# A change to a kernel

A Trainium2 kernel in raw Bass. Each change is traced through the code before it is run; then its result is given, and at the end why.

## The inputs

From the reference program:

~~~python
D_MODEL = 2048
BATCH = 1
SEQ = 256
DEPTH = 1
CHUNK = 64
Q_BLOCK = 128
MIX_WIDTH = D_MODEL
EPS = 1e-6
MLA_HEADS = 8
MLA_Q_LORA = 512
MLA_KV_LORA = 256
MLA_NOPE = 128
MLA_ROPE = 64
MLA_V = 128
ROPE_BASE = 10000.0
SB_HEADS = 8
SB_DIM = 64
FOX_HEADS = 8
FOX_DIM = 64
IN_SIZES = (MLA_Q_LORA, MLA_KV_LORA, MLA_ROPE, 3 * SB_HEADS * SB_DIM, 3 * FOX_HEADS * FOX_DIM, FOX_HEADS)
IN_WIDTH = MLA_Q_LORA + MLA_KV_LORA + MLA_ROPE + 3 * SB_HEADS * SB_DIM + 3 * FOX_HEADS * FOX_DIM + FOX_HEADS
OUT_SIZES = (MLA_HEADS * MLA_V, SB_HEADS * SB_DIM, FOX_HEADS * FOX_DIM)
D_FF = 4 * D_MODEL
kernel_name = 'hybrid_mla_stickbreak_fox_block'
_drawn_inputs = setup_inputs
def setup_inputs(seed: int = 0) -> dict:
    key = jax.random.key(seed)
    ks = jax.random.split(key, 20)
    n = jax.random.normal
    f32 = jnp.float32
    L, D = DEPTH, D_MODEL
    return {
        'x': n(ks[0], (BATCH, SEQ, D), f32),
        'c': n(ks[1], (BATCH, D), f32),
        'w_ada': n(ks[2], (L, D, 6 * D), f32) * (0.5 * D ** -0.5),
        'b_ada': n(ks[3], (L, 6 * D), f32) * 0.01,
        'norm_mix': 1.0 + 0.02 * n(ks[4], (L, D), f32),
        'w_in': n(ks[5], (L, D, IN_WIDTH), f32) * D ** -0.5,
        'q_norm': 1.0 + 0.02 * n(ks[6], (L, MLA_Q_LORA), f32),
        'w_uq': n(ks[7], (L, MLA_Q_LORA, MLA_HEADS * (MLA_NOPE + MLA_ROPE)), f32) * MLA_Q_LORA ** -0.5,
        'kv_norm': 1.0 + 0.02 * n(ks[8], (L, MLA_KV_LORA), f32),
        'w_ukv': n(ks[9], (L, MLA_KV_LORA, MLA_HEADS * (MLA_NOPE + MLA_V)), f32) * MLA_KV_LORA ** -0.5,
        'b_forget': 0.1 * n(ks[10], (L, FOX_HEADS), f32),
        'out_norm': 1.0 + 0.02 * n(ks[11], (L, MIX_WIDTH), f32),
        'w_out': n(ks[12], (L, MIX_WIDTH, D), f32) * MIX_WIDTH ** -0.5,
        'norm_ffn': 1.0 + 0.02 * n(ks[13], (L, D), f32),
        'w_ff1': n(ks[14], (L, D, D_FF), f32) * D ** -0.5,
        'w_ff2': n(ks[15], (L, D_FF, D), f32) * D_FF ** -0.5,
        'final_norm': 1.0 + 0.02 * n(ks[16], (D,), f32),
    }
def setup_inputs(seed=0):
    import zlib
    import numpy as np
    out = dict(_drawn_inputs(seed))
    spreads = {}
    factors = {'b_ada': 2.997,
     'norm_mix': 8.0,
     'q_norm': 8.0,
     'kv_norm': 8.0,
     'b_forget': 8.0,
     'out_norm': 21.845,
     'norm_ffn': 16.76,
     'final_norm': 24.563}
    for name, (base, spread) in spreads.items():
        noise = np.random.default_rng([zlib.crc32(name.encode()), seed]).standard_normal(out[name].shape)
        drawn = base * np.exp(spread * noise) if base else spread * noise
        out[name] = __import__('jax').numpy.asarray(drawn.astype(out[name].dtype))
    for name, factor in factors.items():
        out[name] = (out[name] * factor).astype(out[name].dtype)
    return out
~~~

## The kernel

This version passes the check below. Parts that the changes do not touch are left out, as marked.

~~~python
from contextlib import ExitStack
import numpy as np
import concourse.bass as bass
from concourse import mybir
P = 128
D, S, FF = 2048, 256, 8192
EPS = 1e-6
KT = D // P
H, QL, KVL, NOPE, ROPE, VD = 8, 512, 256, 128, 64, 128
DH = 64
CHUNK, ROPE_BASE = 64, 10000.0
MASKED = -1e30
# ... lines 13 to 21 stand in the diff
LAT_ENDS = [1, 3, 5, 6, 7, 8, 9]
U_OUT = (D // BW) * (KT // UK)
HALF = FF // 2 // P
U_FF1 = (FF // 2 // BW) * (KT // UK)
U_FF2 = (D // BW) * (HALF // UK)
B_LAT = U_IN
B_OUT = B_LAT + U_LAT
B_FF = B_OUT + U_OUT
UNITS = B_FF + 2 * (U_FF1 + U_FF2)
ADA = 4
SH_A, SC_A, G_A, SH_M, SC_M, G_M = range(6)
PARTS = (1, 1, 2, 2, 2)
PART_AT = (0, 1, 2, 4, 6, 8)
BLOCKS = 8
V_BLOCKS = (4, 7)
A_GA, A_SHM, A_SCM, A_GM, A_END = 64, 96, 128, 160, 192
A_EARLY = 18
A_X, A_OUT = A_GA + A_EARLY, A_GA + A_EARLY + 48
WIDE = 7
A_WIDE = A_GA - A_GA % WIDE
# ... lines 42 to 51 left out
def ada_slot(a):
    return a % WIDE if a < A_WIDE else (a - A_WIDE) % ADA
def ada_round(a):
    return a // WIDE + 1 if a < A_WIDE else A_WIDE // WIDE + (a - A_WIDE) // ADA + 1
def ada_before(a):
    return a - WIDE if a < A_WIDE + ADA else a - ADA
# ... lines 58 to 71 left out
K_ROT, K_COS, K_SIN, K_TRI, K_NEG, K_SEL, K_BF = np.cumsum([0, P, S, S, P, P, H]).tolist()
# ... lines 73 to 76 left out
AT_SB, AT_FX, AT_ML = 0, H, 2 * H
LAT_OF = ((0, 1), (2, 3), (4, 5), (6,), (7,), (8,), (9,))
# ... lines 79 to 81 left out
OUT_K = (0, 1, 0, 1, 2, 3, 2, 3, 4, 5, 6, 7, 4, 5, 6, 7) + 2 * tuple(range(8))
OUT_ENDS = (12, 16, 24, 32)
def ada_at(t):
    if t < H:
        return range(A_X + 7 * t // 2, A_X + 7 * (t + 1) // 2)
    at = lambda i: A_X + 28 + 20 * min(15, i) // 15
    return range(at(t - H), at(t - H + 1))
def ada_out(j):
    at = lambda i: A_OUT + (A_GM - A_OUT) * min(25, max(0, i - 4)) // 25
    return range(at(j), at(j + 1))
T_CQ, T_CKV, T_KR, T_F = 0, 4, 6, 7
def hybrid_block(nc, xt_in, cols_in, consts_in, w_ada, weights, out):
    ctx = ExitStack()
    with ctx:
        def sb(name, shape, dt=F32, at=ctx):
# ... lines 97 to 105 stand in the diff
        tmp = sb("tmp", [P, 4, S])
        tmp2 = sb("tmp2", [P, 4, S])
        cols = sb("cols", [P, C_END])
        mod = sb("mod", [P, 6, KT])
        c_act = sb("c_act", [P, KT])
        gain = sb("gain", [P, KT])
        plus_one = sb("plus_one", [P, 2 * KT])
        half_sum = sb("half_sum", [P, 2])
        part_sum = sb("part_sum", [P, 6 * KT])
        rstd = sb("rstd", [P, 2, S])
        small = sb("small", [P, KT])
        row = sb("row", [P, 2, HEADS])
        hss = sb("hss", [P, 2, HEADS])
        hy = sb("hy", [P, 2, HEADS])
        ht = sb("ht", [P, 2, HEADS])
        mx = sb("mx", [P, SOFT, 2])
        with ExitStack() as r:
# ... lines 123 to 130 left out
        with ExitStack() as r:
            pT = sb("pT", [P, 8, S], F32, r)
            with ExitStack() as v:
                qk = sb("qk", [P, 16, S], F32, v)
            oT = sb("oT", [P, 8, 2, S], F32R, r)
            v_sb = sb("v_sb", [P, 2, BW], F32, r)
            v_fx = sb("v_fx", [P, 2, BW], F32, r)
            consts = sb("consts", [P, K_END + 56], F32, r)
            with ExitStack() as v:
                xn = sb("xn", [P, KT, S], F32, v)
            o_tok = sb("o_tok", [P, 2, D], F32, r)
            with ExitStack() as v:
                lat = sb("lat", [P, 6, 2, S], F32R, v)
            with ExitStack() as v:
                ada_more = sb("ada_more", [P, WIDE - ADA, D // 2], F32, v)
                pt = sb("pt", [P, 2, 3 * P], F32, v)
                el = sb("el", [P, 2, 3 * P], F32, v)
                sp = sb("sp", [P, 2, 3 * P], F32, v)
        act = sb("act", [P, HALF, 2, S], F32R)
        ssq = sb("ssq", [P, 4, S])
        sq = sb("sq", [P, 4, S])
        squares = (tmp, tmp2, sq, qk[:, 0:4, :])
        rope_raw = tmp
        ones = cols[:, C_ONE:C_ONE + P]
        ident = cols[:, C_ID:C_ID + P]
        y0 = el[:, :, 0:S]
        fx, fl = tmp2[0:H, 3, :], tmp2[0:H, 2, :]
        packed = consts[:, K_BF:K_END].bitcast(BF16)
        ident16, mask_sb, mask_fox, mask_mla = (packed[:, n * P:(n + 1) * P] for n in range(4))
        def scratch(t):
            return t[:, :, :].rearrange("p a b -> p (a b)")
        probs = [scratch(tmp)[:, i * 384:i * 384 + 384] for i in range(2)]
# ... lines 163 to 169 stand in the diff
        unit_used = sem("unit_used")
        psum_ready = sem("psum_ready")
        psum_free = sem("psum_free")
        ada_done = sem("ada_done")
        silu_step = sem("silu_step")
        c_spread, c_kept = sem("c_spread"), sem("c_kept")
        xn_first, xn_rest = sem("xn_first"), sem("xn_rest")
        t_done = sem("t_done")
        lat_summed = sem("lat_summed")
        one_added = sem("one_added")
        gain_ready = sem("gain_ready")
        zeroed = sem("zeroed")
        x_new = sem("x_new")
        sq_done = sem("sq_done")
        ssq_done = sem("ssq_done")
# ... lines 185 to 223 left out
        def lo_ready(u):
            return (lo_pool, u + 1) if u < B_FF else (lo_vec, u - B_FF + 1)
# ... lines 226 to 237 left out
        def ada_room(a):
            slot = ada_slot(a)
            return ada[:, slot, :] if slot < ADA else ada_more[:, slot - ADA, :]
        def scaled(n):
            return n - 16 if n >= R_FFN else n - 8
        def z_bank(i):
            return ps[1][:, i % 3, :]
        def score_bank(j):
            return (ps[1][:, 0, :], ps[1][:, 1, :], ps[0][:, 0, :])[j % 3]
        def out_group(j):
            return j // 4 if j < H else 2 + (j - H) // 2
        def group_bank(g):
            return ps[1][:, 2 + g % 2, :]
        def soft_place(j):
            return AT_FX + j
        def late_bank(pair):
            return ps[0][:, 1, :] if pair < 4 else ps[0][:, pair % 2, :]
# ... lines 255 to 263 stand in the diff
                if a >= WIDE:
                    sp.wait_ge(ada_done, ada_before(a) + 1)
                sp.dma_start(ada_room(a), w_ada[a, :, :]).then_inc(ada_full[ada_slot(a)], 16)
            sp.dma_start(cols[:, :], cols_in).then_inc(ld_cols, 16)
            load_ada(0)
# ... lines 269 to 306 stand in the diff
                sp.wait_ge(result_ready, 4 * j + 4)
                src = (tmp, tmp2, sq, ssq)[j]
                sp.dma_start(out[:, 4 * j * S:(4 * j + 4) * S], scratch(src)).then_inc(ld_out, 16)
# ... lines 310 to 321 stand in the diff
                    sc.wait_ge(ssq_done, added)
                sc.activation(sq[:, :, :], xT[:, blk:blk + 4, :], ACT.Square).then_inc(sq_done, 1)
            def square_tiles(blocks, added):
                sc.wait_ge(ssq_done, added)
                for n in range(4):
                    sc.wait_ge(x_new, 4 * blocks - 3 + n)
                    sc.activation(sq[:, n, :], xT[:, KT - 4 + n, :], ACT.Square).then_inc(sq_done, 1)
            def rough(n, halves=1):
                sc.wait_ge(mean_done, n)
                sc.activation(y0[:, 0:halves, :], rstd[:, 0:halves, :], ACT.Ln).then_inc(ln_step, 1)
                sc.wait_ge(ln_step, n)
                sc.activation(y0[:, 0:halves, :], y0[:, 0:halves, :], ACT.Exp, scale=-0.5).then_inc(root_done, 1)
            def mix_operand(j):
                sc.wait_ge(gain_ready, j + 1)
                sc.wait_ge(*((xn_first, j + 1) if j < 2 else (xn_rest, j // 2)))
# ... lines 337 to 340 left out
                for k in range(2):
                    ins = sc.activation(tmp[:, 2 * (j % 2) + k, :], xn[:, 2 * j + k, :], ACT.Identity,
                                        bias=mod[:, SH_A, 2 * j + k:2 * j + k + 1],
                                        scale=gain[:, 2 * j + k:2 * j + k + 1])
                ins.then_inc(t_done, 1)
                sc.wait_ge(t_done, j + 1)
                sc.activation(hT[:, 2 * j:2 * j + 2, 0, :], tmp[:, 2 * (j % 2):2 * (j % 2) + 2, :],
                              ACT.Copy).then_inc(op_hi, 1)
            def operand_hi(n, dst, bias):
                sc.wait_ge(t_ready, scaled(n) + 1)
                t = tmp[:, 2 * (n % 2):2 * (n % 2) + 2, :]
                if bias is None:
                    sc.activation(dst[:, :, 0, :], t, ACT.Copy).then_inc(op_hi, 1)
                else:
                    sc.activation(dst[:, 0, 0, :], t[:, 0, :], ACT.Identity, bias=bias[:, 0:1])
                    sc.activation(dst[:, 1, 0, :], t[:, 1, :], ACT.Identity, bias=bias[:, 1:2]).then_inc(op_hi, 1)
            sc.preload_act_table_set("natural_log_exp_and_others")
            sc.wait_ge(ld_cols, 16)
            sc.activation(c_act[:, :], cols[:, C_C:C_C + KT], ACT.Exp, scale=-1.0).then_inc(silu_step, 1)
# ... lines 360 to 375 stand in the diff
                        sc.activation(part_dest(b), part_psum(b, in_use(0, b)), ACT.Copy).then_inc(part_done, 1)
                        sc.wait_ge(part_done, b + 1)
                        sc.sem_inc(psum_free, 1)
                        if b == 5:
                            mix_operand(1)
                    elif p + 1 < len(PARTS):
                        if b == 4:
                            mix_operand(PART_AT[p + 1])
                        if b == (6 if n == 1 else 7):
                            mix_operand(PART_AT[p + 2] - 1)
                    elif b == 3:
                        sc.wait_ge(part_done, 8 * p + 2)
                        sc.activation(sq[:, :, :], pT[:, T_CQ:T_CQ + 4, :], ACT.Square).then_inc(sq_done, 1)
                        sc.activation(tmp2[:, 0:2, :], pT[:, T_CKV:T_CKV + 2, :], ACT.Square).then_inc(sq_done, 1)
                    elif b == 4:
# ... lines 391 to 397 left out
                        sc.activation(qk[:, 0:4, :], qk[:, 0:4, :], ACT.Copy, scale=DH ** -0.5).then_inc(q_scaled, 1)
# ... lines 399 to 404 left out
                    elif b == 7:
                        sc.wait_ge(part_done, 8 * p + 6)
                        sc.activation(qk[:, 8:12, :], qk[:, 8:12, :], ACT.Copy, scale=DH ** -0.5).then_inc(q_scaled, 1)
            dests = [q_nope[:, 0:4, :], q_nope[:, 4:8, :], rope_raw[:, :, :], k_nope[:, 0:4, :],
                     k_nope[:, 4:8, :], v_mla[:, :, 0:BW], v_mla[:, :, BW:2 * BW]]
            def read_latent(n):
                sc.wait_ge(unit_used, B_LAT + LAT_OF[n][-1] + 1)
                src = latents if n >= 5 else quarters(latents)
                sc.activation(dests[n], src, ACT.Copy, scale=(NOPE + ROPE) ** -0.5 if n < 3 else 1.0)\
# ... lines 414 to 440 left out
            def copy_pt(j):
                sc.wait_ge(probs_turned, j + 1)
                sc.wait_ge(out_ready, H - 1 + j)
                sc.activation(pt[:, j % 2, :], score_bank(j)[:, 0:3 * P], ACT.Copy).then_inc(probs_copied, 1)
            def square_outputs(n):
# ... lines 446 to 451 left out
                sc.activation(scratch(tmp2).rearrange("p (q c) -> p q c", q=2), o_tok[:, :, c:c + BW],
# ... lines 453 to 456 left out
                sc.wait_ge(head_ln, 2 * n + 1)
                sc.activation(hy[:, :, at:at + count], hy[:, :, at:at + count], ACT.Exp, scale=-0.5).then_inc(head_ln, 1)
            def out_hi(pair):
                sc.wait_ge(out_turned, pair + 1)
                for k in range(2):
                    kt = (2 * pair + k + 8) % KT
                    dst = oT[:, kt - 8, 0, :] if pair < 4 else hT[:, kt, 0, :]
                    ins = sc.activation(dst, late_bank(pair)[:, k * S:(k + 1) * S], ACT.Copy,
                                        scale=cols[:, C_OUT + kt:C_OUT + kt + 1])
                ins.then_inc(op_hi, 1)
            for t in range(STEPS):
                if 1 <= t < H:
                    read_latent(t - 1)
                if t < H:
# ... lines 471 to 477 stand in the diff
                    sc.wait_ge(forget_step, 6)
                    sc.activation(foxG[32:32 + H, :], foxA[0:H, :], ACT.Copy, scale=-1.0).then_inc(neg_f_ready, 1)
                if 0 <= t - H - 1 < SOFT:
                    soft_probs(t - H - 1)
                if 0 <= t - H - TURN_LAG < SOFT:
                    copy_pt(t - H - TURN_LAG)
                if t == H + 3:
                    square_outputs(0)
                if t == H + 5:
                    head_rough(0, AT_SB, H)
                if t in (H + 10, H + 11):
                    out_hi(t - H - 10)
                if t == H + 12:
                    square_outputs(1)
                if t == H + 14:
                    head_rough(1, AT_FX, H)
# ... lines 494 to 518 stand in the diff
            square_tiles(4, 3)
            rough(3)
            for j in range(8):
                if j == 0:
                    sc.wait_ge(ada_done, A_GM)
                operand_hi(R_FFN + j, hT[:, 2 * j:2 * j + 2, :, :], mod[:, SH_M, 2 * j:2 * j + 2])
            for half in range(2):
                base = B_FF + half * (U_FF1 + U_FF2)
                use1 = (USE_FF1A, USE_FF1B)[half]
# ... lines 528 to 534 stand in the diff
                        sc.wait_ge(relu2, 8 * half + b + 1 + 2 * it)
                        sc.activation(act[:, 4 * b + 8 * it:4 * b + 8 * it + 4, 0, :], tmp2[:, :, :],
                                      ACT.Copy).then_inc(act_hi, 1)
                def down(it, last=False):
# ... lines 539 to 545 stand in the diff
                            square(8 + b + 1, it, 4 * b + 8 * it, 3 + b + 2 * it)
                if half == 0:
                    for it in range(2):
                        down(it)
                else:
                    down(0)
                    down(1, last=True)
            rough(4)
        @block.gpsimd
        def _(gp):
            def add_squares(n):
# ... lines 557 to 566 stand in the diff
            gp.tensor_tensor(t, y, y, ALU.mult).then_inc(first_newton, 1)
            gp.wait_ge(first_newton, 1)
            gp.tensor_tensor(t, t, r, ALU.mult).then_inc(first_newton, 1)
            gp.wait_ge(first_newton, 2)
            gp.tensor_scalar(t, t, -0.5, 1.5, ALU.mult, ALU.add).then_inc(first_newton, 1)
            gp.wait_ge(first_newton, 3)
            gp.tensor_tensor(r, t, y, ALU.mult).then_inc(rstd_ready, 1)
            gp.wait_ge(rstd_ready, 1)
            for k in range(2):
                gp.tensor_tensor(xn[:, 2 * k:2 * k + 2, :], xT[:, 2 * k:2 * k + 2, :],
                                 rstd[:, 0, :].unsqueeze(1).to_broadcast([P, 2, S]), ALU.mult).then_inc(xn_first, 1)
            for u in range(U_IN + 4):
                lo(u)
            gp.wait_ge(unit_used, U_IN)
            gp.memset(foxA[:, :], 0.0).then_inc(fox_filled, 1)
            gp.memset(foxG[:, :], 0.0).then_inc(fox_filled, 1)
            gp.wait_ge(fox_filled, 2)
            gp.memset(foxA[32:32 + H, :], 1.0).then_inc(fox_filled, 1)
            gp.wait_ge(fox_filled, 3)
            gp.memset(foxG[0:H, :], 1.0).then_inc(fox_filled, 1)
            gp.wait_ge(fox_filled, 4)
            def fox_operand(n):
                if n >= 2:
                    gp.wait_ge(scores_done, H + n - 1)
                gp.tensor_scalar(foxB[:, n % 2, :], foxG[:, :], consts[:, K_SEL + n:K_SEL + n + 1], None,
                                 ALU.mult).then_inc(fox_b_ready, 1)
            cos4 = consts[:, K_COS:K_COS + S].unsqueeze(1).to_broadcast([P, 4, S])
            for v in range(4, 10):
                lo(B_LAT + v)
            gp.wait_ge(neg_f_ready, 1)
            fox_operand(0)
            fox_operand(1)
            gp.wait_ge(latent_read, 3)
            gp.tensor_tensor(q_rope[:, :, :], rope_raw[:, :, :], cos4, ALU.mult).then_inc(rope_term, 1)
            for v in range(10, 10 + LAG):
                lo(B_LAT + v)
            gp.wait_ge(rope_turned, 1)
            gp.wait_ge(rope_term, 1)
            gp.tensor_tensor(q_rope[:, :, :], q_rope[:, :, :], tmp2[:, :, :], ALU.add).then_inc(rope_done, 1)
            for n in range(2, H):
                fox_operand(n)
            for n, at in enumerate((AT_SB, AT_FX)):
                gp.wait_ge(head_scaled, n + 1)
                for q in range(2):
                    o = o_tok[:, q, H * VD + n * BW:H * VD + (n + 1) * BW].rearrange("p (h d) -> p h d", d=DH)
                    gp.tensor_tensor(o, o, hss[:, q, at:at + H].unsqueeze(2).to_broadcast([P, H, DH]),
                                     ALU.mult).then_inc(normed, 1)
            for j in range(U_OUT - LAG):
                lo(B_OUT + LAG + j)
# ... lines 616 to 623 stand in the diff
            for b in range(3):
                add_squares(13 + b + 1)
# ... lines 626 to 635 stand in the diff
                if A_GA <= a < A_GM:
                    m = ada_part(a)
                    second = a >= A_OUT or A_X <= a < A_X + A_EARLY
                    part, c = part_sum[:, m:m + 1], crep_ps[half]
                else:
                    second = half == 1
                    part, c = half_sum[:, a % 2:a % 2 + 1], crep_ps[half] if a < A_GA else c_rep[:, half * D // 2:(half + 1) * D // 2]
                bias = cols[:, C_B + KT * g + kt:C_B + KT * g + kt + 1] if g not in (SC_A, SC_M) else \
                    plus_one[:, kt:kt + 1] if g == SC_A else plus_one[:, KT + kt:KT + kt + 1]
                ve.wait_ge(ada_full[ada_slot(a)], 16 * ada_round(a))
                if a >= 2:
                    ve.wait_ge(ada_done, a - 1)
                ve.tensor_tensor_reduce(out=room, in0=room, scale=1.0,
                                        scalar=part if second else bias, in1=c, op0=ALU.mult, op1=ALU.add,
                                        accum_out=mod[:, g, kt:kt + 1] if second else part
# ... lines 651 to 671 left out
            def scaled_pair(n, src, g, half):
                if n >= 2:
                    ve.wait_ge(op_lo, n - 1)
                for k in range(2):
                    ins = ve.scalar_tensor_tensor(out=slot_of(n)[:, k, :], in0=src[:, k, :], scalar=g[:, k:k + 1],
                                                  in1=rstd[:, half, :], op0=ALU.mult, op1=ALU.mult)
                ins.then_inc(t_ready, 1)
            def operand_lo(n, dst, bias):
                ve.wait_ge(op_hi, n + 1)
                if bias is None:
                    ve.tensor_tensor(dst[:, :, 1, :], slot_of(n), dst[:, :, 0, :].bitcast(F32),
                                     ALU.subtract).then_inc(op_lo, 1)
                else:
                    for k in range(2):
                        ins = ve.scalar_tensor_tensor(out=dst[:, k, 1, :], in0=slot_of(n)[:, k, :],
                                                      scalar=bias[:, k:k + 1], in1=dst[:, k, 0, :].bitcast(F32),
                                                      op0=ALU.add, op1=ALU.subtract)
                    ins.then_inc(op_lo, 1)
# ... lines 690 to 693 left out
            def add_block(p, b):
# ... lines 695 to 698 left out
                ve.wait_ge(unit_used, 8 * PART_AT[p] + PARTS[p] * (b + 1))
# ... lines 700 to 702 left out
            def gate_block(use, used, step, blocks, blk, g, it):
                ve.wait_ge(unit_used, used + step * it)
                for n in range(4):
                    x = xT[:, blk + n, :]
                    ins = ve.scalar_tensor_tensor(out=x, in0=set_of(use)[:, n, :], scalar=mod[:, g, blk + n:blk + n + 1],
                                                  in1=x, op0=ALU.mult, op1=ALU.add).then_inc(x_new, 1)
                ve.wait_ge(x_new, 4 * blocks + 4 + 8 * it)
# ... lines 710 to 723 left out
            def mix_gain(j):
                ve.wait_ge(ada_done, 8 * j + 8)
                for k in range(2 * j, 2 * j + 2):
                    ins = ve.tensor_scalar(gain[:, k:k + 1], mod[:, SC_A, k:k + 1],
                                           cols[:, C_MIX + k:C_MIX + k + 1], None, ALU.mult)
                ins.then_inc(gain_ready, 1)
            def mix_lo(j):
                ve.wait_ge(op_hi, j + 1)
                ve.tensor_tensor(hT[:, 2 * j:2 * j + 2, 1, :], tmp[:, 2 * (j % 2):2 * (j % 2) + 2, :],
                                 hT[:, 2 * j:2 * j + 2, 0, :].bitcast(F32), ALU.subtract).then_inc(op_lo, 1)
            def latent_means():
# ... lines 735 to 737 left out
                for k, n_feat in enumerate((QL, KVL)):
                    ins = ve.tensor_scalar(rstd[:, k, :], banks[:, 0, k * S:(k + 1) * S], 1.0 / n_feat, EPS,
                                           ALU.mult, ALU.add)
                ins.then_inc(mean_done, 1)
                ve.wait_ge(ld_const, 16)
                ve.tensor_tensor(sp[:, 0, 0:S], pT[:, T_KR, :], consts[:, K_COS:K_COS + S], ALU.mult).then_inc(kr_term, 1)
                ve.wait_ge(kr_turned, 1)
                ve.tensor_tensor(sp[:, 1, 0:S], banks[:, 1, 0:S], consts[:, K_SIN:K_SIN + S],
# ... lines 746 to 748 left out
                ve.tensor_tensor(pT[:, T_KR, :], sp[:, 0, 0:S], sp[:, 1, 0:S], ALU.add).then_inc(rope_done, 1)
# ... lines 750 to 812 left out
            ve.scalar_tensor_tensor(out=fx, in0=fx, scalar=0.0, in1=fl, op0=ALU.min,
                                    op1=ALU.subtract).then_inc(forget_step, 1)
            sin4 = consts[:, K_SIN:K_SIN + S].unsqueeze(1).to_broadcast([P, 4, S])
            def softplus(i):
# ... lines 817 to 819 left out
                ve.scalar_tensor_tensor(out=sp[:, i % 2, :], in0=z_bank(i)[:, 0:3 * P], scalar=0.0,
# ... lines 821 to 858 left out
            def out_lo(pair):
                ve.wait_ge(op_hi, R_O + pair + 1)
                for k in range(2):
                    kt = (2 * pair + k + 8) % KT
                    dst = oT[:, kt - 8, :, :] if pair < 4 else hT[:, kt, :, :]
                    ins = ve.scalar_tensor_tensor(
                        out=dst[:, 1, :], in0=late_bank(pair)[:, k * S:(k + 1) * S],
                        scalar=cols[:, C_OUT + kt:C_OUT + kt + 1], in1=dst[:, 0, :].bitcast(F32),
                        op0=ALU.mult, op1=ALU.subtract)
                ins.then_inc(op_lo, 1)
# ... lines 869 to 917 left out
            for n in range(H):
                for q in range(2):
                    o = o_tok[:, q, n * VD:(n + 1) * VD]
                    ins = ve.tensor_scalar(o, o, hss[:, q, AT_ML + n:AT_ML + n + 1], None, ALU.mult)
                if n % 2 == 1:
                    ins.then_inc(normed_mla, 1)
# ... lines 924 to 926 left out
            def gate_out(b):
                gate_block(USE_OUT + b, B_OUT + OUT_ENDS[b], 0, b, 4 * b, G_A, 0)
            for j in range(U_OUT):
                for a in ada_out(j):
                    ada_tile(a)
                if j >= U_OUT - LAG:
                    lo(B_FF + j - U_OUT + LAG)
                if j in (12, 16, 24):
                    gate_out((12, 16, 24).index(j))
# ... lines 936 to 948 left out
            for half in range(2):
                base = B_FF + half * (U_FF1 + U_FF2)
                use1 = (USE_FF1A, USE_FF1B)[half]
                for it in range(8):
                    for j in range(8):
                        lo(base + LAG + 8 * it + j)
                        if half == 0 and j == 1 and it == 0:
                            ve.wait_ge(c_kept, 2)
                        if half == 0 and j % 2 == 1:
                            ada_tile(A_GM + 4 * it + j // 2)
                    n = 8 * half + it + 1
# ... lines 960 to 962 left out
                    ve.scalar_tensor_tensor(out=tmp2[:, :, :], in0=set_of(use1 + it), scalar=0.0, in1=tmp[:, :, :],
# ... lines 964 to 968 left out
                    ve.tensor_tensor(act[:, 4 * it:4 * it + 4, 1, :], tmp2[:, :, :],
                                     act[:, 4 * it:4 * it + 4, 0, :].bitcast(F32), ALU.subtract).then_inc(act_lo, 1)
# ... lines 971 to 973 left out
                def down(it, last=False):
                    for b in range(2):
                        for j in range(16):
                            if not (last and b == 1 and j >= 16 - LAG):
                                lo(base + U_FF1 + LAG + 32 * it + 16 * b + j)
                        gate_block(use2 + b + 2 * it, base + U_FF1 + 16 * b + 16, 32, 4 + 4 * half + b,
                                   4 * b + 8 * it, G_M, it)
                if half == 0:
                    for it in range(2):
                        down(it)
                else:
                    down(0)
                    down(1, last=True)
            ve.wait_ge(psum_ready, READY_END)
            mean(USE_END, 0, 0, D).then_inc(mean_done, 1)
            invert(4)
            for k in range(KT):
                dst = (tmp, tmp2, sq, ssq)[k // 4]
                ve.scalar_tensor_tensor(out=dst[:, k % 4, :], in0=xT[:, k, :], scalar=cols[:, C_FIN + k:C_FIN + k + 1],
                                        in1=rstd[:, 0, :], op0=ALU.mult, op1=ALU.mult).then_inc(result_ready, 1)
        @block.tensor
        def _(pe):
            def take(use):
# ... lines 997 to 1003 stand in the diff
                for k in range(UK):
                    for n in range(4):
                        w = w_hi[:, slot, k, n * P:(n + 1) * P]
                        for half in range(2):
                            pe.matmul(acc[:, n, :], w, rhs[:, kt0 + k, half, :],
                                      start=first and k == 0 and n % 2 == 0 and half == 0, stop=False,
                                      skip_group_check=True)
# ... lines 1011 to 1021 stand in the diff
                    for t in range(2):
                        for half in range(2):
                            pe.matmul(acc[:, t, :], lhs[:, kt0 + k, half, t * P:(t + 1) * P], w_hi[:, slot, k, :],
                                      start=first and k == 0 and half == 0, stop=False, skip_group_check=True)
# ... lines 1026 to 1032 stand in the diff
                take(use)
                for j in range(units):
                    (turned_unit if turned else unit)(u0 + j, split(use), rhs, kt0 + UK * j, ready(j), j == 0,
                                                      j == units - 1)
            def residual_sums(use, bank, added, squares):
                s = ps[use % 2][:, bank, 0:S]
                pe.wait_ge(ssq_done, added)
                for k in range(4):
                    pe.matmul(s, ones, ssq[:, k, :], start=(k == 0), stop=False)
                for k in range(4):
                    pe.wait_ge(sq_done, squares + k + 1)
                    ins = pe.matmul(s, ones, sq[:, k, :], start=False, stop=(k == 3))
                ins.then_inc(psum_ready, 1)
            def keep_warm(n):
                for _ in range(n):
# ... lines 1048 to 1052 left out
            for h in range(2):
                for k in range(8):
                    ins = pe.matmul(crep_ps[h][:, k * P:(k + 1) * P],
                                    c_act[:, 8 * h + k:8 * h + k + 1].to_broadcast([P, P]), ident,
                                    start=True, stop=True)
                ins.then_inc(c_spread, 1)
            for k in range(KT):
                if k % 4 == 0:
                    pe.wait_ge(sq_done, k // 4 + 1)
                ins = pe.matmul(ps[0][:, 0, 0:S], ones, squares[k // 4][:, k % 4, :], start=(k == 0), stop=(k == KT - 1))
            ins.then_inc(psum_ready, 1)
            pe.wait_ge(ada_done, 6)
            keep_warm(5)
            for p, n in enumerate(PARTS):
                for b in range(BLOCKS):
                    product(8 * PART_AT[p] + n * b, n, in_use(p, b), hT, 2 * PART_AT[p],
                            lambda j: (op_lo, PART_AT[p] + j + 1), turned=b in V_BLOCKS)
                    if p + 1 == len(PARTS) and b == 3:
# ... lines 1071 to 1073 left out
                        for k in range(4):
                            ins = pe.matmul(banks[:, 0, 0:S], ones, sq[:, k, :], start=(k == 0), stop=False,
                                            skip_group_check=True)
                        ins.then_inc(lat_summed, 1)
                        pe.wait_ge(sq_done, 6)
                        for k in range(2):
                            ins = pe.matmul(banks[:, 0, S:2 * S], ones, tmp2[:, k, :], start=False, stop=(k == 1),
                                            skip_group_check=True)
                        ins.then_inc(lat_summed, 1)
# ... lines 1083 to 1085 left out
            def latent(n):
# ... lines 1087 to 1090 left out
                units = LAT_OF[n]
                for j, v in enumerate(units):
                    (turned_unit if n >= 5 else unit)(B_LAT + v, latents, lat, (0 if n < 3 else 4) + UK * j,
                                                      (op_lo, R_CQ + j + 1 if n < 3 else R_CKV + 1),
                                                      j == 0, j == len(units) - 1)
            def rotate_queries():
                pe.wait_ge(latent_read, 7)
                for b in range(2):
                    ins = pe.matmul(latents[:, b, :], consts[:, K_ROT:K_ROT + P],
                                    rope_raw[:, 2 * b:2 * b + 2, :], start=True, stop=True)
                ins.then_inc(psum_ready, 1)
# ... lines 1102 to 1116 left out
            def stick_sums(i):
                z, e = z_bank(i), sp[:, i % 2, :]
# ... lines 1119 to 1135 left out
            def soft_scores(j):
# ... lines 1137 to 1153 left out
                for q in range(2):
                    for m, (lhs, rhs) in enumerate(terms):
                        pe.matmul(s[:, q * P:(2 * q + 1) * P], lhs[:, q * P:(q + 1) * P], rhs[:, 0:(q + 1) * P],
                                  start=q == 0 and m == 0, stop=False, skip_group_check=True)
                    ins = pe.matmul(s[:, 2 * q * P:(2 * q + 1) * P], ident16, mask, start=False, stop=q == 1,
                                    skip_group_check=True)
                ins.then_inc(scores_done, 1)
            def turn(j):
                pe.wait_ge(probs_ready, j + 1)
                for b in range(3):
                    ins = pe.transpose(score_bank(j)[:, b * P:(b + 1) * P], probs[j % 2][:, b * P:(b + 1) * P], ident)
                ins.then_inc(probs_turned, 1)
# ... lines 1166 to 1175 left out
            def out_turn(pair):
# ... lines 1177 to 1183 left out
                for k in range(2):
                    kt = (2 * pair + k + 8) % KT
                    for q in range(2):
                        c = k * S + q * P
                        ins = pe.transpose(late_bank(pair)[:, c:c + P], o_tok[:, q, kt * P:(kt + 1) * P], ident)
                ins.then_inc(out_turned, 1)
            def out_unit(j):
# ... lines 1191 to 1197 left out
                unit(B_OUT + j, split(USE_OUT + b), oT if k < 4 else hT, 2 * (k % 4), (op_lo, R_O + k + 1),
# ... lines 1199 to 1224 left out
            for j in range(2, U_OUT):
# ... lines 1226 to 1231 left out
            for half in range(2):
                base = B_FF + half * (U_FF1 + U_FF2)
                use1, use2 = ((USE_FF1A, USE_FF2A), (USE_FF1B, USE_FF2B))[half]
                for b in range(8):
                    product(base + 8 * b, 8, use1 + b, hT, 0, lambda j: (op_lo, R_FFN + j + 1))
                for b in range(4):
                    product(base + U_FF1 + 16 * b, 16, use2 + b, act, 0, lambda j: (act_lo, 8 * half + j // 2 + 1))
# ... lines 1239 to 1242 left out
def shape_constants():
    c = np.zeros((P, K_END), np.float32)
    m = np.arange(P)
    low = m % ROPE < ROPE // 2
    c[m[low] + ROPE // 2, K_ROT + m[low]] = -1.0
    c[m[~low] - ROPE // 2, K_ROT + m[~low]] = 1.0
# ... lines 1249 to 1262 left out
def units_of(w):
    k, n = w.shape
    return w.reshape(k // (UK * P), UK, P, n // BW, BW).transpose(3, 0, 2, 1, 4).reshape(-1, P, UC)
def kernel(x, c, w_ada, b_ada, norm_mix, w_in, q_norm, w_uq, kv_norm, w_ukv, b_forget,
           out_norm, w_out, norm_ffn, w_ff1, w_ff2, final_norm):
    import concourse.bacc as bacc
# ... lines 1269 to 1278 left out
    parts = [w_in[UK * P * at:UK * P * (at + n)] for at, n in zip(PART_AT, PARTS)]
# ... lines 1280 to 1284 left out
        parts += [w_ff1[:, h * FF // 2:(h + 1) * FF // 2], w_ff2[h * FF // 2:(h + 1) * FF // 2]]
    parts = [units_of(w) for w in parts]
    parts[before_out] = parts[before_out][[8 * b + k for b, k in zip(OUT_BLOCK, OUT_K)]]
    weights = np.concatenate(parts)
    ada = a(w_ada)[0].T.reshape(6, KT, P, D)
    ada = np.stack([ada[g, kt, :, half * (D // 2):(half + 1) * (D // 2)] for g, kt, half in map(ada_of, range(A_END))])
    cols = np.zeros((P, C_END), f32)
    for at, v in ((C_B, a(b_ada)[0]), (C_MIX, a(norm_mix)[0]), (C_FFN, a(norm_ffn)[0]),
                  (C_OUT, a(out_norm)[0]), (C_FIN, final_norm), (C_QN, a(q_norm)[0]), (C_KVN, a(kv_norm)[0])):
        v = feature_columns(v)
        cols[:, at:at + v.shape[1]] = v
    cols[:, C_C:C_C + D // P] = feature_columns(a(c)[0])
    cols[:H, C_BF] = a(b_forget)[0]
    cols[:, C_ONE:C_ONE + P] = 1.0
    cols[:, C_ID:] = np.eye(P, dtype=f32)
# ... lines 1300 to 1306 stand in the diff
    r = run_bass_kernel_spmd(nc, [{f"in_{n}": v for n, v in arrays.items()}], core_ids=[0])
    got = r.results[0]["y"]
    return np.ascontiguousarray(got.reshape(P, KT, S).transpose(2, 1, 0).reshape(1, S, D))
~~~

## The check

Each version is built for the chip and then run in the instruction-level simulator with its race detector on. The run must end, and the outputs must be finite and agree with the reference within bounds. A version can fail by a data race, a semaphore race, a deadlock, NaN or inf, wrong values, a read of memory that it has not written, or a refusal by the build. The simulator fills memory that was never written with NaN and refuses most reads of bytes that still belong to an earlier tile.

## Change 1, to the kernel above

~~~diff
--- before.py
+++ after.py
@@ -13,9 +13,9 @@
 BW = 512
 UK = 2
 UC = UK * BW
-RING = 4
+RING = 6
+LOADS = 9
 LAG = RING
-AHEAD = LAG + RING
 U_IN = 8 * (KT // UK)
 U_UQ, U_UKV = 3 * (QL // P // UK), 4 * (KVL // P // UK)
 U_LAT = U_UQ + U_UKV
@@ -97,9 +97,10 @@
             return at.enter_context(nc.sbuf_tensor(name, shape, dt))
         def sem(name):
             return ctx.enter_context(nc.semaphore(name))
-        raw = sb("raw", [P, RING, UK, BW])
+        with ExitStack() as r:
+            raw = sb("raw", [P, LOADS, UK, BW], F32, r)
+        w_lo = sb("w_lo", [P, LOADS, UK, BW], F32R)
         w_hi = sb("w_hi", [P, RING, UK, BW], F32R)
-        w_lo = sb("w_lo", [P, RING, UK, BW], F32R)
         xT = sb("xT", [P, KT, S])
         ada = sb("ada", [P, ADA, D // 2])
         c_rep = sb("c_rep", [P, D])
@@ -163,7 +164,7 @@
         ps = [ctx.enter_context(nc.psum_tensor(f"ps{i}", [P, 4, 512], F32)) for i in range(2)]
         ld_cols, ld_const, ld_out = sem("ld_cols"), sem("ld_const"), sem("ld_out")
         ld_x = [sem(f"ld_x{i}") for i in range(4)]
-        raw_full = [sem(f"raw_full{i}") for i in range(RING)]
+        raw_full = [sem(f"raw_full{i}") for i in range(LOADS)]
         ada_full = [sem(f"ada_full{i}") for i in range(WIDE)]
         hi_done = sem("hi_done")
         lo_pool, lo_vec = sem("lo_pool"), sem("lo_vec")
@@ -255,9 +256,9 @@
         @block.sync
         def _(sp):
             def load_unit(u):
-                slot = u % RING
-                if u >= RING:
-                    sp.wait_ge(*lo_ready(u - RING))
+                slot = u % LOADS
+                if u >= LOADS:
+                    sp.wait_ge(unit_used, u - LOADS + 1)
                 sp.dma_start(raw[:, slot, :, :].rearrange("p k n -> p (k n)"),
                              weights[u, :, :]).then_inc(raw_full[slot], 16)
             def load_ada(a):
@@ -269,38 +270,47 @@
             for b in range(4):
                 sp.dma_start(xT[:, 4 * b:4 * b + 4, :].rearrange("p k t -> p (k t)"),
                              xt_in[:, 4 * b * S:(4 * b + 4) * S]).then_inc(ld_x[b], 16)
-            for a in range(1, 6):
+            for a in range(1, 7):
                 load_ada(a)
-            load_unit(0)
-            load_ada(6)
-            load_ada(7)
-            for u in range(1, RING):
+            u, ahead = 0, 7
+            for _ in range(LOADS - 1):
                 load_unit(u)
-            u, ahead = RING, 8
+                u += 1
+                if ahead < WIDE + 5:
+                    load_ada(ahead)
+                    ahead += 1
             for p, n in enumerate(PARTS):
                 if p + 2 == len(PARTS):
                     sp.dma_start(consts[:, 0:K_END], consts_in).then_inc(ld_const, 16)
                 for b in range(BLOCKS):
                     stop = ada_in_part(p, b).stop
-                    while ahead < (stop + WIDE - 2 if stop + WIDE - 2 <= A_WIDE else stop + ADA - 2):
+                    room = stop + (WIDE if stop + WIDE <= A_WIDE else ADA) - 1
+                    for _ in range(n):
+                        if ahead < room:
+                            load_ada(ahead)
+                            ahead += 1
+                        load_unit(u)
+                        u += 1
+                    while ahead < room:
                         load_ada(ahead)
                         ahead += 1
-                    for _ in range(n):
-                        load_unit(u)
-                        u += 1
             for t in range(STEPS):
                 while ahead < ada_at(t).stop + ADA:
                     load_ada(ahead)
                     ahead += 1
-                for v in LAT_OF[t - 1] if 1 <= t < H else (-4, -3, -2, -1) if t == 0 else ():
-                    load_unit(B_LAT + AHEAD + v)
+                for _ in LAT_OF[t] if t < len(LAT_OF) else ():
+                    load_unit(u)
+                    u += 1
+            load_unit(u)
+            u += 1
             for j in range(U_OUT):
-                load_unit(B_OUT + AHEAD + j)
+                load_unit(u)
+                u += 1
                 while ahead < ada_out(j).stop + ADA:
                     load_ada(ahead)
                     ahead += 1
-            for j in range(UNITS - B_FF - AHEAD):
-                load_unit(B_FF + AHEAD + j)
+            for j in range(UNITS - u):
+                load_unit(u + j)
                 if j % 2 == 1 and A_GM + j // 2 + ADA < A_END:
                     load_ada(A_GM + j // 2 + ADA)
             for j in range(4):
@@ -310,12 +320,11 @@
             sp.wait_ge(ld_out, 64)
         @block.scalar
         def _(sc):
-            def hi(u0, step, it, j):
-                slot = (u0 + j) % RING
-                sc.wait_ge(raw_full[slot], 16 * ((u0 + j) // RING + 1) + (16 * step // RING) * it)
-                if u0 + j >= RING:
-                    sc.wait_ge(unit_used, u0 + j - RING + 1 + step * it)
-                sc.activation(w_hi[:, slot, :, :], raw[:, slot, :, :], ACT.Copy).then_inc(hi_done, 1)
+            def hi(u):
+                sc.wait_ge(raw_full[u % LOADS], 16 * (u // LOADS + 1))
+                if u >= RING:
+                    sc.wait_ge(unit_used, u - RING + 1)
+                sc.activation(w_hi[:, u % RING, :, :], raw[:, u % LOADS, :, :], ACT.Copy).then_inc(hi_done, 1)
             def square(blocks, it, blk, added):
                 sc.wait_ge(x_new, 4 * blocks + 8 * it)
                 if added:
@@ -360,16 +369,16 @@
             for b in range(4):
                 sc.wait_ge(ld_x[b], 16)
                 sc.activation(squares[b][:, :, :], xT[:, 4 * b:4 * b + 4, :], ACT.Square).then_inc(sq_done, 1)
-            hi(0, 0, 0, 0)
+            hi(0)
             rough(1)
             mix_operand(0)
             for u in range(1, RING):
-                hi(0, 0, 0, u)
+                hi(u)
             u = RING
             for p, n in enumerate(PARTS):
                 for b in range(BLOCKS):
                     for _ in range(n):
-                        hi(0, 0, 0, u)
+                        hi(u)
                         u += 1
                     if p == 0:
                         sc.wait_ge(unit_used, b + 1)
@@ -471,7 +480,7 @@
                     soft_parts(t)
                 if 1 <= t < H:
                     for v in LAT_OF[t - 1]:
-                        hi(B_LAT + LAG, 0, 0, v)
+                        hi(B_LAT + LAG + v)
                 if 1 <= t <= H:
                     stick_probs(t - 1)
                 if t == 3:
@@ -494,25 +503,24 @@
                 if t == H + 16:
                     square_outputs(2)
                 if t == H + 17:
-                    hi(B_OUT + LAG, 0, 0, 0)
+                    hi(B_OUT + LAG + 0)
             out_hi(2)
-            hi(B_OUT + LAG, 0, 0, 1)
+            hi(B_OUT + LAG + 1)
             out_hi(3)
-            hi(B_OUT + LAG, 0, 0, 2)
+            hi(B_OUT + LAG + 2)
             square_outputs(3)
-            hi(B_OUT + LAG, 0, 0, 3)
+            hi(B_OUT + LAG + 3)
             head_rough(2, AT_ML, H)
             sc.wait_ge(c_kept, 2)
             sc.activation(crep_ps[1], c_rep[:, D // 2:D], ACT.Copy).then_inc(c_back, 1)
             for j in range(4, 7):
-                hi(B_OUT + LAG, 0, 0, j)
+                hi(B_OUT + LAG + j)
             out_hi(4)
             out_hi(5)
-            hi(B_OUT + LAG, 0, 0, 7)
             out_hi(6)
             out_hi(7)
-            for j in range(8, U_OUT):
-                hi(B_OUT + LAG, 0, 0, j)
+            for j in range(7, U_OUT):
+                hi(B_OUT + LAG + j)
                 if j in (13, 17, 25):
                     b = (13, 17, 25).index(j)
                     square(b + 1, 0, 4 * b, b)
@@ -528,7 +536,7 @@
                 for it in range(4):
                     for b in range(2):
                         for j in range(8):
-                            hi(base + LAG, 16, it, 8 * b + j)
+                            hi(base + LAG + 16 * it + 8 * b + j)
                         sc.wait_ge(unit_used, base + 8 * b + 8 + 16 * it)
                         sc.wait_ge(squared, 8 * half + b + 2 * it)
                         sc.activation(tmp[:, :, :], set_of(use1 + b + 2 * it), ACT.Relu).then_inc(relu_done, 1)
@@ -539,7 +547,7 @@
                     for b in range(2):
                         for j in range(16):
                             if not (last and b == 1 and j >= 16 - LAG):
-                                hi(base + U_FF1 + LAG, 32, it, 16 * b + j)
+                                hi(base + U_FF1 + LAG + 32 * it + 16 * b + j)
                         if last and b == 1:
                             square_tiles(12, 6)
                         elif half == 1:
@@ -557,10 +565,10 @@
                 gp.wait_ge(sq_done, n)
                 gp.tensor_tensor(ssq[:, :, :], ssq[:, :, :], sq[:, :, :], ALU.add).then_inc(ssq_done, 1)
             def lo(u):
-                slot = u % RING
+                slot = u % LOADS
                 gp.wait_ge(hi_done, u + 1)
-                gp.tensor_tensor(w_lo[:, slot, :, :], raw[:, slot, :, :],
-                                 w_hi[:, slot, :, :].bitcast(F32), ALU.subtract).then_inc(lo_pool, 1)
+                gp.tensor_tensor(w_lo[:, slot, :, :], raw[:, slot, :, :], w_hi[:, u % RING, :, :].bitcast(F32),
+                                 ALU.subtract).then_inc(lo_pool, 1)
             gp.memset(pT[:, 0, :], 1.0).then_inc(warm_ready, 1)
             y, t, r = y0[:, 0, :], tmp2[:, 0, :], rstd[:, 0, :]
             gp.wait_ge(root_done, 1)
@@ -616,8 +624,8 @@
                 if j == 8:
                     gp.memset(ssq[:, :, :], 0.0).then_inc(zeroed, 1)
                     gp.wait_ge(zeroed, 1)
-                if j in (14, 18, 26):
-                    add_squares(6 + (14, 18, 26).index(j) + 1)
+                if j in (14, 18, 25):
+                    add_squares(6 + (14, 18, 25).index(j) + 1)
             gp.wait_ge(rstd_ready, 3)
             gp.memset(ssq[:, :, :], 0.0).then_inc(zeroed, 1)
             gp.wait_ge(zeroed, 2)
@@ -626,10 +634,10 @@
         @block.vector
         def _(ve):
             def lo(u):
-                slot = u % RING
+                slot = u % LOADS
                 ve.wait_ge(hi_done, u + 1)
-                ve.tensor_tensor(w_lo[:, slot, :, :], raw[:, slot, :, :],
-                                 w_hi[:, slot, :, :].bitcast(F32), ALU.subtract).then_inc(lo_vec, 1)
+                ve.tensor_tensor(w_lo[:, slot, :, :], raw[:, slot, :, :], w_hi[:, u % RING, :, :].bitcast(F32),
+                                 ALU.subtract).then_inc(lo_vec, 1)
             def ada_tile(a):
                 room = ada_room(a)
                 g, kt, half = ada_of(a)
@@ -997,7 +1005,7 @@
                 if use >= 1:
                     pe.wait_ge(psum_free, use)
             def unit(u, banks, rhs, kt0, ready, first, last):
-                slot = u % RING
+                slot, low = u % RING, w_lo[:, u % LOADS, :, :]
                 acc = quarters(banks)
                 pe.wait_ge(*ready)
                 pe.wait_ge(hi_done, u + 1)
@@ -1011,11 +1019,11 @@
                 pe.wait_ge(*lo_ready(u))
                 for k in range(UK):
                     for n in range(4):
-                        ins = pe.matmul(acc[:, n, :], w_lo[:, slot, k, n * P:(n + 1) * P], rhs[:, kt0 + k, 0, :],
+                        ins = pe.matmul(acc[:, n, :], low[:, k, n * P:(n + 1) * P], rhs[:, kt0 + k, 0, :],
                                         start=False, stop=last and k == UK - 1, skip_group_check=True)
                 ins.then_inc(unit_used, 1)
             def turned_unit(u, acc, lhs, kt0, ready, first, last):
-                slot = u % RING
+                slot, low = u % RING, w_lo[:, u % LOADS, :, :]
                 pe.wait_ge(*ready)
                 pe.wait_ge(hi_done, u + 1)
                 for k in range(UK):
@@ -1026,7 +1034,7 @@
                 pe.wait_ge(*lo_ready(u))
                 for k in range(UK):
                     for t in range(2):
-                        ins = pe.matmul(acc[:, t, :], lhs[:, kt0 + k, 0, t * P:(t + 1) * P], w_lo[:, slot, k, :],
+                        ins = pe.matmul(acc[:, t, :], lhs[:, kt0 + k, 0, t * P:(t + 1) * P], low[:, k, :],
                                         start=False, stop=last and k == UK - 1, skip_group_check=True)
                 ins.then_inc(unit_used, 1)
             def product(u0, units, use, rhs, kt0, ready, turned=False):
@@ -1300,7 +1308,7 @@
     xt = a(x)[0].reshape(S, KT, P).transpose(2, 1, 0).reshape(P, -1)
     arrays = {"xt": xt, "cols": cols, "consts": shape_constants(), "ada": ada, "weights": weights}
     arrays = {n: np.ascontiguousarray(v) for n, v in arrays.items()}
-    nc = bacc.Bacc("TRN2", target_bir_lowering=False, num_devices=1)
+    nc = bacc.Bacc("TRN2", target_bir_lowering=False, num_devices=1, dynamic_dma_scratch_size=1024)
     aps = [nc.dram_tensor(f"in_{n}", v.shape, F32, kind="ExternalInput").ap() for n, v in arrays.items()]
     y = nc.dram_tensor("y", (P, KT * S), F32, kind="ExternalOutput").ap()
     hybrid_block(nc, *aps, y)
~~~

### Trace

1. Hunks in order.
   - Constants: `RING` 4 to 6, so `LAG` 6; `LOADS = 9`; `AHEAD` goes.
   - Buffers: `raw` gets 9 slots in a stack that closes at once, then `w_lo` gets 9 slots; `w_hi` gets 6.
   - `raw_full`: 9 semaphores.
   - `load_unit`: slot `u % LOADS`, waits `unit_used`.
   - SP order: units and `ada` tiles interleaved, the running `u`.
   - `hi(u)`: absolute index; its call sites; output `hi` number 7 moves after `out_hi(7)`.
   - `lo` on both engines: new slots; the third `add_squares` moves from j 26 to 25.
   - PE units: `low` from slot `u % LOADS`.
   - Builder: `dynamic_dma_scratch_size=1024`.

2. Does `w_lo` overwrite `raw`? `raw` is released before `w_lo` is allocated with the same shape and element size, so slot s of both is the same 4096 bytes per partition. For unit u: DMA writes `raw`, `hi(u)` reads it after `raw_full`, `lo(u)` waits `hi_done, u + 1` and computes in place, and PE reads after `lo_ready(u)`. The in-place operation has identical input and output patterns in 4-byte elements. The Trainium skill's VectorE page makes split-port overlap a hazard for single-source modes, and excludes `tensor_tensor` from those. Order inside the slot holds.

3. Is a slot refilled too early? Unit 9 takes slot 0 and waits `unit_used, 1`, posted by unit 0's last low matmul. PE had waited for `hi_done` 1 and `lo_pool` 1, so both earlier readers are covered. Unit 115 takes slot 7 and waits 107, which covers unit 106, whose `lo` is VectorE's; `lo_ready` switches to `lo_vec` there. `raw_full[7]` must reach 16*(115//9+1) = 208 for unit 115, its 13th load (7, 16, ..., 115). Only one load per slot is in flight. This closes.

4. Is `w_hi` safe with six slots? `hi(6)` waits `unit_used, 1`; unit 0's `lo` had read slot 0 before PE could post it. `hi(111)` waits 106. Every slot reader precedes `unit_used`.

5. Is every unit converted once? U_IN=64, U_LAT=10, B_OUT=74, U_OUT=32, B_FF=106, UNITS=362. Scalar does 0..5, then 64 more to 69, latents 70..79, outputs 80..111, then 112 onward; `16 - LAG` omits six at the end, finishing at 361. The Pool loop keeps a literal 4: `range(U_IN + 4)` gives 0..67. Does that leave 68 and 69 out? `range(4, 10)` gives 68..73, `range(10, 10 + LAG)` gives 74..79, and `U_OUT - LAG` = 26 trips give 80..105. VectorE starts at j=26 with 106..111, then 112 onward. No hole or repeat.

6. Could SP block at the start? Tiles 0..6 fill seven places; unit 0 follows, then tile 7 waits `ada_done` 1, up to tile 11 waiting 5. The printed consumer `mix_gain(0)` needs eight tiles and runs before `mix_operand(0)`, which precedes `hi(1)`. Tile 7 needs only tile 0 finished. Units 0..7 load after that, and unit 8 has no wait.

7. Middle of the input product. Before block (p,b) SP has loaded 8 + 8*PART_AT[p] + n*b units; scalar in that block reaches at most index 6 + 8*PART_AT[p] + n*b + n - 1, with n at most 2, so no load of that SP block is needed. `room` is stop+6 or stop+3. Its last tile waits `ada_done` stop-1 at most, which needs no tile beyond that same block; under stop+3, when a is 60 to 66, the previous occupant is a-7, which is earlier still. The exact `ada_in_part` line is left out, but `mix_gain` needs 8 tiles per pair. No cycle shows.

8. Latent steps. SP has reached 72. Step 0 loads 72, 73 (waits 64, 65); step 6 loads 81 (wait 73); 82 follows the loop (wait 74). Scalar step 1 runs `hi(70)`, `hi(71)`, already loaded. `hi(B_LAT + LAG + v)` waits `unit_used` B_LAT + v + 1, independent of LAG. Pool needs `hi(79)` before `rope_turned`; that runs at t=7, after `read_latent(6)`, which feeds `rotate_queries`. `hi(80)` at H+17 has its data from step 5. Tile loads keep ADA places, and at 3.5 tiles per step the tiles of step t+1 are issued before SP waits in step t. PE's step loop is left out; the printed waits form no cycle.

9. The output phase. Before `out_hi(6)`, scalar now has high parts through B_OUT+12, though `hi` number 7 moved later. With the old lag, number 7 itself gave only B_OUT+11, so units needed before the last turns still have theirs. `hi(B_OUT+10..12)` waits for units 4..6, whose `OUT_K` is 2, 3, 2, supplied by `out_hi(2)` and `out_hi(3)` earlier. No cycle.

10. Why j=25? Pool has 26 trips, so 26 would never be reached. At j=25 it does `lo(105)`, then waits for the square scalar issues after `hi(105)` at its own j=25. That square needs `x_new` 12 from `gate_out(2)` at VectorE j=24, and `ssq_done` 2 from Pool j=18. `square_tiles(4, 3)` then finds the third addition.

11. Feed-forward. SP enters with u=115 and makes 247 trips to 361. Trip j waits B_FF+1+j. VectorE step s does `lo(B_FF+6+s)`, loaded by trip s-3; tile 160+s//2 from s=8 comes from trip s-8. SP's tile at trip 1 is 164, wait 161, given by VectorE step 1. The bound stops at j=55, tile 191. `hi` indices for half 0 end at B_FF+133, where half 1 starts. The last `lo` skips the same six.

12. Space. The old three buffers took 48 KiB per partition, the new two take 36+24 = 60 KiB, growth 12288 bytes. The scratch reserve falls to 1024; the Trainium skill's SBUF page gives 16 KiB as the carveout for software descriptors, so 15360 bytes return. The printed DMAs all go from SP, which that skill's DMA page says needs no SBUF ring. The total cannot be formed, but the balance is negative. Five more semaphores are small against the 256 on the core, of which some are reserved.

13. Other aliases: `ada_more` shares with `lat`, but only tiles up to 62 use it, done before the latents by the tile count of step 7. `consts` still loads at p=3; its new neighbours only move addresses.

14. Forecast: no fault is found. The riskiest new access is the DMA into `raw` over bytes PE reads as `w_lo`; it is closed by `sp.wait_ge(unit_used, u - LOADS + 1)`. What remains is left-out lines affecting deadlock and the scratch size.

Verdict before the run: it passes the check (chance of passing: 84 in 100).

### Result

The version passed the check. It also gave the right result on a Trainium2 chip.

## Why change 1 passed

A near version deadlocked:

~~~text
DeadlockException: Deadlock detected!
simulate(): machine quiescent with 39 timeline(s) still parked — deadlock:
  Core 0: PL waits for DVE, DVE waits for PE, PE waits for PL.
  Core 0: PL is stuck at I-3036 (Memset, kernel.py:630): rstd_ready (Sem145) is 2 and must be >= 
~~~

From that version to this one:

~~~diff
--- before.py
+++ after.py
@@ -625,6 +625,6 @@
                     gp.memset(ssq[:, :, :], 0.0).then_inc(zeroed, 1)
                     gp.wait_ge(zeroed, 1)
-                if j in (14, 18, 26):
-                    add_squares(6 + (14, 18, 26).index(j) + 1)
+                if j in (14, 18, 25):
+                    add_squares(6 + (14, 18, 25).index(j) + 1)
             gp.wait_ge(rstd_ready, 3)
             gp.memset(ssq[:, :, :], 0.0).then_inc(zeroed, 1)
~~~

The easiest place to break was the Pool loop `for j in range(U_OUT - LAG):`. `LAG = RING` and `RING` is now 6, so the loop makes 32 - 6 = 26 trips, j = 0 to 25. With `RING = 4` it made 28, so 26 was a valid trip in the passing kernel.

The line that keeps the new version right is `if j in (14, 18, 25):`, which places the third `add_squares` on the last trip. There Pool first does `lo(105)`. Scalar's third square follows its `hi(105)` and waits for `x_new` 12 from `gate_out(2)` and the second `ssq_done`, given at j = 18. None of these depends on Pool's third addition, so it can complete.

The near version kept 26, which its loop cannot reach. By the code, the third `ssq_done` is then missing and `square_tiles(4, 3)` cannot pass. The message shows Pool at the Memset after `gp.wait_ge(rstd_ready, 3)` with the semaphore at 2, in a cycle with DVE and PE. PE's wait is likely `pe.wait_ge(ssq_done, added)`; the message does not name it.

The deciding rule comes from the code: a semaphore wait needs an increment that some trip issues.

The trace in hindsight. The forecast was right. Step 10 decided it: 26 trips, and j = 25 is the last. Two side remarks are false.

Step 6: "Units 0..7 load after that". Unit 0 is issued before tile 7; only units 1 to 7 follow it.

Step 11: "end at B_FF+133, where half 1 starts". Half 1 starts at B_FF+134 (128 + 6).

Steps 7, 8 and 9 rested partly on left-out lines (`ada_in_part`, the PE loops); the pass settles their doubt about deadlock. Step 12 could not form the space total; the successful build settles it. The chip run gave the right result.

To carry over. When a ring depth also sets a lag that shortens a loop, check that every literal trip number tested inside that loop is still reached, and that each later wait still gets its increments.
